# A change to a kernel

A Trainium2 kernel in raw Bass. Each change is traced through the code before it is run; then its result is given, and at the end why.

## The inputs

From the reference program:

~~~python
D_MODEL = 1024
BATCH = 1
SEQ = 512
DEPTH = 4
N_MIXERS = 3
EXPAND = 2
D_INNER = EXPAND * D_MODEL
POOL_WINDOWS = (2, 4, 8, 16)
N_POOL_GROUPS = len(POOL_WINDOWS)
POOL_GROUP = D_INNER // N_POOL_GROUPS
CONV_WIDTH = 3
N_HEADS = 16
QK_NOPE_DIM = 128
QK_ROPE_DIM = 64
V_HEAD_DIM = D_INNER // N_HEADS
Q_LORA_RANK = 384
KV_LORA_RANK = 256
MLA_IN_DIM = Q_LORA_RANK + KV_LORA_RANK + QK_ROPE_DIM + D_INNER
ATTN_SCALE = (QK_NOPE_DIM + QK_ROPE_DIM) ** -0.5
ROPE_BASE = 10000.0
Q_BLOCK = 128
NORM_EPS = 1e-6
MAX_POS_OFFSET = 1024
N_POOL = (DEPTH + 2) // 3
N_CONV = (DEPTH + 1) // 3
N_MLA = DEPTH // 3
DEPTH_2 = 1
HEAD_DIM = 64
SWA_HEADS = 4
SWA_KV_HEADS = 2
SWA_WINDOW = 128
SWA_BLOCK = 128
MOBA_HEADS = 4
MOBA_BLOCK = 256
MOBA_TOPK = 3
MOBA_QCHUNK = 64
DN_HEADS = 4
DN_HEAD_DIM = 128
DN_CONV = 4
DN_CHUNK = 64
D_FF = 2816
FFN_CONV = 3
NEG_INF = -1e30
SWA_Q = SWA_HEADS * HEAD_DIM
SWA_KV = SWA_KV_HEADS * HEAD_DIM
MOBA_W = MOBA_HEADS * HEAD_DIM
def setup_inputs(seed=0):
    out = dict(first_inputs(seed))
    for name, value in second_inputs(seed + 1).items():
        if name != "x":
            out[name + "_2"] = value
    return out
def setup_inputs(seed=0):
    import zlib
    import numpy as np
    out = dict(_drawn_inputs(seed))
    spreads = {}
    factors = {'mla_norm': 8.0,
     'mla_q_norm': 8.0,
     'mla_kv_norm': 8.0,
     'swa_sinks_2': 64.0,
     'ffn_conv_b_2': 3.436}
    for name, (base, spread) in spreads.items():
        noise = np.random.default_rng([zlib.crc32(name.encode()), seed]).standard_normal(out[name].shape)
        drawn = base * np.exp(spread * noise) if base else spread * noise
        out[name] = __import__('jax').numpy.asarray(drawn.astype(out[name].dtype))
    for name, factor in factors.items():
        out[name] = (out[name] * factor).astype(out[name].dtype)
    return out
~~~

## The kernel

This version passes the check below. Parts that the changes do not touch are left out, as marked.

~~~python
import concourse.bass as bass
import concourse.mybir as mybir
from contextlib import ExitStack
F32 = mybir.dt.float32
F32R = mybir.dt.float32r
I32 = mybir.dt.int32
ALU = mybir.AluOpType
ACT = mybir.ActivationFunctionType
AX = mybir.AxisListType
P = 128
S = 512
D = 1024
# ... lines 13 to 33 left out
RING = 4
# ... lines 35 to 59 left out
HEAD_PAIRS = 8
def up_tiles():
    tiles, units, held = [], 0, 0
    def add(kind, ends):
# ... lines 64 to 66 left out
        tiles.append((kind, units if ends else None, held))
    for p in range(HEAD_PAIRS):
        for kind, ends in (("q0", 1), ("q1", 1), ("rope", 1), ("k0", 0), ("swap", 0), ("k1", 1)):
            add(kind, ends)
        for blk in range(4 if p == 0 else 2 if p < HEAD_PAIRS - 1 else 0):
            add("v", 2 if blk == (3 if p == 0 else 1) else 0)
    return tiles
UP_TILES = up_tiles()
UPS_OF_PAIR = [i for i, (kind, _, _) in enumerate(UP_TILES) if kind == "q0"]
UP_UNITS = max(u for _, u, _ in UP_TILES if u)
# ... lines 77 to 89 left out
class Steps:
    def __init__(self, names):
        self.names, self.value = names, {name: n + 1 for n, name in enumerate(names)}
        assert len(self.value) == len(names)
        self.made = 0
    def next(self, name):
        assert self.names[self.made] == name, (self.names[self.made], name)
        self.made += 1
        return self.made
    def __getitem__(self, name):
        return self.value[name]
FRONT = ("z0", "v0", "v1", "v2", "v3", "z1", "k0", "k1", "k2", "z2", "k3", "ba", "q0", "q1", "z3", "q2", "q3")
# ... lines 102 to 112 left out
def mixer_steps():
# ... lines 114 to 129 left out
    def turned(k):
        pe.append(("t", k))
        act.append(("pc", k))
    def valued(k):
        if k >= 0:
            pe.append(("pv", k))
            act.append(("mc", k))
# ... lines 137 to 183 left out
def program(nc, x_in, stream, params_in, consts_in, consts2_in, pos_in, out, phases):
    ctx = ExitStack()
    with ctx:
        def sb(name, shape, dt=F32, on=ctx):
            return on.enter_context(nc.sbuf_tensor(name, shape, dt))
        def sem(name):
            return ctx.enter_context(nc.semaphore(name))
# ... lines 191 to 197 left out
        late = ExitStack()
# ... lines 199 to 204 left out
        late.close()
        late = ExitStack()
# ... lines 207 to 209 left out
        late.close()
        late = ExitStack()
        v_heads = sb("v_heads", [P, 2, 4, S], F32, late)
        pr = sb("pr", [P, 2, 2, S], F32, late)
        pt = sb("pt", [P, 2, 2, S], F32, late)
        late.close()
        xh = sb("xh", [P, DT, S], F32R)
        xl = sb("xl", [P, DT, S], F32R)
        w_stage = sb("w_stage", [P, RING, S])
        w_hi = sb("w_hi", [P, RING, S], F32R)
        w_lo = sb("w_lo", [P, RING, S], F32R)
        stat_over = ExitStack()
        bias_b = sb("bias_b", [P, 4, S], F32, stat_over)
        stat_over.close()
        stat_over = ExitStack()
# ... lines 225 to 230 stand in the diff
        sq = sb("sq", [P, 2, S])
        ssum = sb("ssum", [P, S])
        cs = sb("cs", [P, S])
        ssum_gain = cs
        prod = sb("prod", [P, S])
        r_final = prod
        spare = ExitStack()
        act_l = sb("act_l", [P, FT, S], F32R, spare)
        act_h = sb("act_h", [P, FT, S], F32R, spare)
        zone = ExitStack()
        upad = sb("upad", [P, 2, PAD + S], F32, zone)
        wsum = sb("wsum", [P, S], F32, zone)
        z4 = sb("z4", [P, 4, S], F32, zone)
        zone.close()
        zone = ExitStack()
# ... lines 246 to 250 left out
        zone.close()
        zone = ExitStack()
        gpad = sb("gpad", [P, 2, 2 + S], F32, zone)
        yg = sb("yg", [P, 2, S], F32, zone)
        y = sb("y", [P, DT, S], F32, zone)
        zone.close()
        spare.close()
        over = ExitStack()
        lat = sb("lat", [P, 5, S], F32, over)
        pos_i = sb("pos_i", [P, S], I32, over)
        turns_i = sb("turns_i", [P, S], I32, over)
        turns = sb("turns", [P, S], F32, over)
        angle = sb("angle", [P, 2, S], F32, over)
        tk = sb("tk", [P, S], F32, over)
        rlat = sb("rlat", [P, S], F32, over)
        sum_kv = sb("sum_kv", [P, S], F32, over)
# ... lines 267 to 281 stand in the diff
        kb, decay = mixed[:, 0:4, :], mixed[:, 4:8, :]
        zc = sb("zc", [P, 4, S], F32, over)
        qf = sb("qf", [P, 4, S], F32, over)
        a_q = sb("a_q", [P, 2, S], F32, over)
        raw = sb("raw", [P, S], F32, over)
        rows = sb("rows", [P, S], F32, over)
        a_kv = sb("a_kv", [P, 2, S], F32, over)
        b_v = sb("b_v", [P, 2, S], F32, over)
        reset = sb("reset", [P, S], F32, over)
        cy = sb("cy", [P, 2, S], F32, over)
        kf = sb("kf", [P, 4, S], F32, over)
        vf = sb("vf", [P, 4, S], F32, over)
        b_q = sb("b_q", [P, 2, S], F32, over)
        b_k = sb("b_k", [P, 2, S], F32, over)
        xt = sb("xt", [P, 4, 4, CHUNK], F32, over)
        sb("behind_xt", [P, 4, 4, CHUNK], F32, over)
        squares_over = ExitStack()
        squares8 = sb("squares8", [P, 8, S], F32, squares_over)
        squares_over.close()
# ... lines 301 to 316 left out
        over.close()
# ... lines 318 to 350 left out
        lath_done = sem("lath_done")
        extra_done = sem("extra_done")
        scores_done = sem("scores_done")
        bias_done = sem("bias_done")
        exp_done = sem("exp_done")
        probs_done = sem("probs_done")
        turned = sem("turned")
        pt_done = sem("pt_done")
        pv_done = sem("pv_done")
        og_done = sem("og_done")
        up_done = sem("up_done")
        up_taken = sem("up_taken")
        v_taken = sem("v_taken")
        sums_done = sem("sums_done")
        probs2_done = sem("probs2_done")
        k_rope_in = sem("k_rope_in")
# ... lines 367 to 372 stand in the diff
        conv_done = sem("conv_done")
        heads_in = sem("heads_in")
        pair_scaled = sem("pair_scaled")
        gated = sem("gated")
        x_scaled = sem("x_scaled")
        mix_pe, mix_dve, mix_act = sem("mix_pe"), sem("mix_dve"), sem("mix_act")
        PE_STEP, DVE_STEP, ACT_STEP = (Steps(names) for names in mixer_steps())
        def banks(i):
            return proj[:, i, :] if i < BANKS else aux[:, i - BANKS, :]
        def blocks_of(ap):
            return ap.rearrange("p (b k) -> p b k", k=P)
        def level(l):
            return consts2[:, l * CHUNK:l * CHUNK + CHUNK].unsqueeze(1).broadcast_to([P, 4, CHUNK])
        def head_bank(h, i):
            return (aux if i == 0 else proj)[:, h, :]
        def compact(ap):
# ... lines 389 to 403 left out
        def norm_bank(blk):
            return aux[:, 0, :] if blk % 2 else proj[:, SPARE_BANK, :]
        def update_bank(h):
            return proj[:, 2 + h, :] if h < 2 else aux[:, h - 2, :]
        def pair_heads(tl):
            return (tl, tl + 2) if tl < 2 else (2 * tl - 4, 2 * tl - 3)
        def bias_of(k, head):
            w = pair_of(k)[3]
            return bias_a[:, head, 2 * P - w:] if k < 8 else bias_b[:, head, 4 * P - w:]
        block = ctx.enter_context(nc.Block())
        def par(name, f):
            at = f + PARAMS[name]
            return params[:, bass.ds(at, 1)]
        def con(name, n=1, at=0):
            return consts[:, CONSTS[name] + at:CONSTS[name] + at + n]
        def split_after(n):
# ... lines 420 to 425 stand in the diff
            _, ends, held = UP_TILES[j]
            if ends is not None:
                eng.wait_ge(slot_free, first + ends + RING)
            else:
                eng.wait_ge(up_done, held)
        def up_free(eng, j):
            if j >= 2:
                before = [kind for kind, _, _ in UP_TILES[:j - 1]]
                of_v = before.count("v")
                if before[-1] == "v":
                    eng.wait_ge(v_taken, of_v)
                else:
                    eng.wait_ge(up_taken, len(before) - of_v)
        def score_banks(qb, w):
            return aux[:, 2 * (qb % 2):2 * (qb % 2) + 2, 0:w]
        def stat(kind, qb):
            at = 4 * kind + 2 * (qb % 2)
            return small[:, at:at + 2]
        MAXIMUM, BIAS, SUM, INVERSE = range(4)
        attention_unit = n_units(phases[:phases.index("mla")]) - RING + 2 * 22 if "mla" in phases else 0
# ... lines 446 to 448 left out
        def _(sp):
# ... lines 450 to 477 left out
        def _(pool):
            pool.memset(ones[:, :], 1.0).then_inc(stage_free, RING)
            def lo(i, s, first):
                pool.wait_ge(hi_done, i * RING + (first + s + 1))
                at = (first + s) % RING
                pool.tensor_tensor(w_lo[:, at, :], w_stage[:, at, :], w_hi[:, at, :].bitcast(F32),
                                   ALU.subtract).then_inc(stage_free, 1)
# ... lines 485 to 495 left out
            first = attention_unit + 10
# ... lines 497 to 526 left out
        def _(pe):
# ... lines 528 to 575 left out
            def project_out(k_tiles, per_tile, al_first):
                with Rolled(pe, DT // 4, {unit: 4 * per_tile, tile: 4}):
                    for t in range(4):
                        products(tile.n % BANKS, k_tiles, of_act, (lambda k: pe.wait_ge(al_done, al_first + k + 1)) if t == 0 else None)
# ... lines 580 to 588 left out
            def residual_sums():
# ... lines 590 to 595 left out
                for j, f in enumerate(RESIDUAL_ON_PE):
# ... lines 597 to 607 left out
            def latent_attention():
# ... lines 609 to 623 left out
                assert unit.n == attention_unit and tile.n % BANKS == 2
                ups = iter(range(len(UP_TILES)))
                def up(stationary_blocks, latent, at=0):
                    j = next(ups)
                    kind, ends, _ = UP_TILES[j]
# ... lines 629 to 632 left out
                    o, slot = up_bank(j), unit.n % RING
# ... lines 634 to 647 left out
                def swap_up():
                    j = next(ups)
                    up_free(pe, j)
                    pe.matmul(up_bank(j), con("swap", P), q_sin[:, :], start=True, stop=True).then_inc(up_done, 1)
                def v_up(blk, last):
                    j = next(ups)
                    up_free(pe, j)
                    pe.wait_ge(stage_free, unit.now(2 + RING))
                    o, toks = up_bank(j), slice(blk * P, blk * P + P)
                    for k in range(2):
                        slot = (unit.n + k) % RING
                        pe.matmul(o, lat_h[:, 3 + k, toks], w_hi[:, slot, :], start=(k == 0), stop=False)
                        pe.matmul(o, lat_l[:, 3 + k, toks], w_hi[:, slot, :], start=False, stop=False)
                        mm = pe.matmul(o, lat_h[:, 3 + k, toks], w_lo[:, slot, :], start=False, stop=(k == 1))
                        if last:
                            mm.then_inc(slot_free, 1)
                    if last:
                        unit.up(2)
                    else:
                        mm.then_inc(up_done, 1)
                def scores(p, qb):
                    n, w = 4 * p + qb, (qb + 1) * P
                    if qb == 0:
                        pe.wait_ge(up_taken, 6 * p + 6)
                        pe.wait_ge(q_rope_lo, 2 * p + 2)
                    if n >= 2:
# ... lines 674 to 680 stand in the diff
                    mm.then_inc(scores_done, 1)
                def turn(p, qb):
                    for h in (1, 0):
                        pe.wait_ge(probs2_done if h else probs_done, 4 * p + qb + 1)
                        for kb in range(qb + 1):
                            keys = slice(kb * P, kb * P + P)
                            mm = pe.transpose(score_banks(qb, S)[:, h, keys], pr[:, qb % 2, h, keys], con("ident", P))
                    mm.then_inc(turned, 1)
                def values(p, qb):
                    pe.wait_ge(pt_done, 4 * p + qb + 1)
                    if qb == 0:
                        pe.wait_ge(v_taken, 4 * (p // 2) + 4)
                        if p:
                            pe.wait_ge(og_done, 2 * p)
                        else:
                            pe.wait_ge(taken, tile.now() + BANKS)
# ... lines 697 to 727 left out
                for p in range(HEAD_PAIRS):
                    more = p < HEAD_PAIRS - 1
                    if p:
                        values(p - 1, 3)
                    if not more:
# ... lines 733 to 772 left out
            def made(ins, name):
                ins.then_inc(mix_pe, 1)
                PE_STEP.next(name)
# ... lines 776 to 799 left out
            def tiles(n):
                for _ in range(n):
# ... lines 802 to 850 left out
            def inverse():
# ... lines 852 to 872 left out
                for half in range(2):
                    for first in (0, 2):
                        pair = ((first, CHUNK * half), (first + 1, CHUNK - CHUNK * half))
                        for h, r in pair:
                            if half:
# ... lines 878 to 880 left out
                        for blk in range(4):
                            for h, r in pair:
# ... lines 883 to 885 left out
                                if blk == 3:
                                    made(mm, ("wt" if half else "wh", h))
# ... lines 888 to 895 left out
            def attend(k):
                _, qb, first, w = pair_of(k)
# ... lines 898 to 902 left out
                for t in range(2):
                    part = slice(64 * t, 64 * t + 64)
                    q, keys = (a_q[part, tl, :], a_kv[part, 0, :]) if tl < 2 else (b_q[part, tl - 2, :], b_k[part, tl - 2, :])
# ... lines 906 to 939 left out
            def turn_values_in(blk):
# ... lines 941 to 944 left out
                for i, v in enumerate((a_kv[:, 1, :], b_v[:, 0, :], b_v[:, 1, :])):
# ... lines 946 to 959 left out
            def values(k, outputs_read):
# ... lines 961 to 966 left out
                for kb_ in range(w // P):
                    for t, head in enumerate(pair_heads(tl)):
# ... lines 969 to 1055 left out
            for n, ph in enumerate(phases):
# ... lines 1057 to 1088 left out
        def _(act):
            unit, tile = Count(), Count()
            logs = Count()
            sqs, hs, stds, als, prods, silus, gates, xs = (Count() for _ in range(8))
            def his(n):
                for _ in range(n):
                    u = unit.n
                    pair = (u // 2) % 2
                    value = 16 * (u // RING + 1)
                    if unit.i is not None:
                        value = unit.i * (unit.per // RING * 16) + value
                    act.wait_ge(loaded[pair], value)
                    act.wait_ge(slot_free, unit.now(1))
                    act.activation(w_hi[:, u % RING, :], w_stage[:, u % RING, :], ACT.Copy).then_inc(hi_done, 1)
                    unit.up()
# ... lines 1104 to 1118 left out
            def deviation(ahead, twice=False):
                if ahead:
                    his(4)
                if twice:
# ... lines 1123 to 1131 left out
                    his(2)
# ... lines 1133 to 1139 left out
            def out_tiles(per_tile, gain, ahead, twice):
                act.preload_act_table_set(LOG_AND_EXP)
                with Rolled(act, DT // 4, {unit: 4 * per_tile, tile: 4, sqs: 8 if twice else 4, hs: 4 if gain else 0}) as i:
                    for t in range(4):
                        his(per_tile)
# ... lines 1145 to 1147 left out
            def grouped_out_tiles_of_y():
                for t in range(DT):
                    later = 1 if t >= TOGETHER else 0
                    his(2 * TOGETHER if t == 0 else later)
                    act.wait_ge(slot_free, unit.now(later))
                    square(proj[:, tile.n % BANKS, :])
                    his(later)
                    tile.up()
                deviation(False)
            def out_tiles_of_y(per_tile):
                act.preload_act_table_set(LOG_AND_EXP)
                with Rolled(act, DT // 4, {unit: 4 * per_tile, tile: 4, sqs: 4}):
                    for t in range(4):
                        his(per_tile - 1)
                        act.wait_ge(slot_free, unit.now(1))
                        square(proj[:, tile.n % BANKS, :])
                        his(1)
                        tile.up()
                deviation(False)
            def updated_tiles(gain, ahead):
                for f in range(DT):
# ... lines 1169 to 1171 left out
                    if ahead and f >= DT - 4:
                        his(1)
                deviation(False)
            def operand(slot, wait, value):
                act.wait_ge(wait, value)
                act.activation(act_h[:, slot, :], prod[:, :], ACT.Copy).then_inc(ah_done, 1)
            def latent_attention():
                act.dma_start(pos_i[:, :], pos_in).then_inc(pos_loaded, 16)
                for t in range(5):
                    his(2)
                    act.wait_ge(taken, tile.up() + BANKS)
                    square(lat[:, t, :])
                his(2)
# ... lines 1185 to 1189 left out
                his(2)
                for f in range(5):
                    if f in (1, 3):
                        his(2)
                    act.wait_ge(mul_done, f + 1)
                    gain_f = par("q_norm", f) if f < 3 else par("kv_norm", f - 3)
                    act.activation(lat_h[:, f, :], lat[:, f, :], ACT.Identity, scale=gain_f).then_inc(lath_done, 1)
                his(2)
                for t in range(IT):
                    if t >= 4:
                        his(2)
                    act.wait_ge(taken, tile.up() + BANKS)
                    act.activation(zs[:, t, :], zs[:, t, :], ACT.Silu).then_inc(silu_done, 1)
                    silus.up()
                    if t == 8:
                        for i, table in enumerate((cs, sn)):
                            act.wait_ge(angle_done, i + 1)
                            act.activation(table[:, :], angle[:, i, :], ACT.Sin).then_inc(cs_done, 1)
                    if t == 14:
                        act.wait_ge(k_rot_done, 1)
# ... lines 1210 to 1215 stand in the diff
                    act.activation(v_heads[:, quad % 2, blk, :], up_bank(j), ACT.Copy).then_inc(v_taken, 1)
                def expo(p, qb):
                    n, w = 4 * p + qb, (qb + 1) * P
                    act.wait_ge(bias_done, n + 1)
                    if n >= 2:
                        act.wait_ge(turned, n - 1)
                    for h in range(2):
                        e = act.activation(pr[:, qb % 2, h, 0:w], score_banks(qb, w)[:, h, :], ACT.Exp,
                                           bias=stat(BIAS, qb)[:, h:h + 1], scale=SCALE, accum_out=stat(SUM, qb)[:, h:h + 1])
                    e.then_inc(exp_done, 1)
                def copy_turned(p, qb):
                    n, w = 4 * p + qb, (qb + 1) * P
                    act.wait_ge(turned, n + 1)
                    if n >= 2:
                        act.wait_ge(pv_done, n - 1)
                    act.activation(pt[:, qb % 2, :, 0:w], score_banks(qb, w), ACT.Copy).then_inc(pt_done, 1)
                def rope_hi(p):
# ... lines 1233 to 1245 stand in the diff
                expo(0, 0)
                expo(0, 1)
                for p in range(HEAD_PAIRS):
                    more = p < HEAD_PAIRS - 1
                    if more:
# ... lines 1251 to 1259 stand in the diff
                        his(1)
                    expo(p, 3)
# ... lines 1262 to 1268 stand in the diff
                        take_v(p // 2 + 1, 2 * (p % 2) + 1)
                        his(2)
                    if more:
                        expo(p + 1, 0)
                        expo(p + 1, 1)
                heads_hi(HEAD_PAIRS - 1)
            def hybrid_mixer():
                act.dma_start(consts2[:, :], consts2_in).then_inc(consts2_loaded, 16)
                ins, convs = Count(), Count()
                def made(i, name):
                    i.then_inc(mix_act, 1)
                    act.wait_ge(mix_act, ACT_STEP.next(name))
                made(act.activation(nega[32:36, :], params[32:36, PARAMS["a_log"]:PARAMS["a_log"] + 1], ACT.Exp), "nega")
                made(act.activation(nega[32:36, :], nega[32:36, :], ACT.Copy, scale=-1.0), "minus")
                def conv_tile(to, square_to=None):
# ... lines 1284 to 1290 left out
                def front_tile(i):
                    kind, h = FRONT[i][0], int(FRONT[i][1]) if FRONT[i] != "ba" else 0
                    if kind == "z":
                        act.wait_ge(taken, tile.now() - 1 + BANKS)
                        made(act.activation(zc[:, h, :], zc[:, h, :], ACT.Silu), ("zs", h))
                    elif kind == "v":
                        conv_tile(vf[:, h, :])
                    elif kind == "k":
                        conv_tile(kf[:, h, :], squares8[:, h, :])
                    elif kind == "q":
                        conv_tile(qf[:, h, :], squares8[:, 4 + h, :])
                for i in range(len(FRONT)):
                    his(FIRST_HIS[i] if i < len(FIRST_HIS) else 2)
# ... lines 1304 to 1309 left out
                def his_of(tiles):
                    his(2 * tiles)
# ... lines 1312 to 1340 left out
                for h in HEADS:
                    act.wait_ge(mix_pe, PE_STEP["vt", h])
                    for blk in range(4):
                        ins = act.activation(vbeta[:, h, blk, :], head_bank(h, 0)[:, blk * P:blk * P + P], ACT.Copy,
# ... lines 1345 to 1347 left out
                for h in HEADS:
                    act.wait_ge(mix_dve, DVE_STEP["kbe", h])
                    for blk in range(4):
                        ins = act.activation(kdec[:, h, blk, :], head_bank(h, 0)[:, blk * P:blk * P + P], ACT.Copy,
# ... lines 1352 to 1354 left out
                for h in HEADS:
                    act.wait_ge(mix_pe, PE_STEP["x1", h])
                    made(act.activation(x_mat[:, h, :, :], compact(head_bank(h, 0)), ACT.Copy), ("xc", h))
# ... lines 1358 to 1361 left out
                for l in range(1, LEVELS):
                    for h in HEADS:
                        act.wait_ge(mix_pe, PE_STEP[f"y{l}", h])
                        made(act.activation(y_mat[:, h, :, :], compact(head_bank(h, 1)), ACT.Copy), (f"yc{l}", h))
# ... lines 1366 to 1368 left out
                    for i in range(2 * l - 2, 2 * l) if l <= BIASES // 2 else ():
# ... lines 1370 to 1373 left out
                        made(act.activation(to, dist, ACT.Copy, scale=-slope), ("fill", i))
                for h in HEADS:
                    act.wait_ge(mix_pe, PE_STEP["wt", h])
                    made(act.activation(vf[:, h, :], head_bank(h, 0), ACT.Copy, scale=-1.0), ("nw", h))
                def values_in(blk):
                    act.wait_ge(mix_pe, PE_STEP["av", blk])
                    made(act.activation(v_tok[:, blk, :, :], blocks_of(aux[:, 2 + blk % 2, 0:3 * P]), ACT.Copy), ("avc", blk))
# ... lines 1381 to 1394 left out
                def turned(k):
                    w = pair_of(k)[3]
                    act.wait_ge(mix_pe, PE_STEP["t", k])
                    made(act.activation(probs_t[:, k % 2, :, 0:w], aux[:, 2:4, 0:w], ACT.Copy), ("pc", k))
                def outputs_in(c):
                    act.wait_ge(mix_pe, PE_STEP["o", c])
                    made(act.activation(mixed[:, 4:8, c * CHUNK:c * CHUNK + CHUNK],
                                        aux[:, 1, 0:4 * CHUNK].rearrange("p (h k) -> p h k", k=CHUNK), ACT.Copy), ("oc", c))
                def valued(k):
# ... lines 1404 to 1407 left out
                    made(act.activation(mixed[:, tl, qb * P:qb * P + P], aux[:, 1, 2 * P:3 * P], ACT.Copy), ("mc", k))
                    if qb == 3 and tl < 3:
                        hi_of_mixed(tl)
                def hi_of_mixed(k):
                    act.activation(act_h[:, k, :], mixed[:, k, :], ACT.Copy).then_inc(ah_done, 1)
# ... lines 1413 to 1459 left out
            for f in range(DT):
                act.wait_ge(x_loaded[f if f < 2 else f // 2 + 1], 16)
                operand_hi(f, NORM_OF[phases[0]])
                if f < 4:
                    his(1)
# ... lines 1465 to 1467 left out
            for f in range(DT):
                square(x[:, f, :])
                if f % 2:
                    his(1)
            act.wait_ge(consts_loaded, 32)
            deviation(False)
            for n, ph in enumerate(phases):
# ... lines 1475 to 1477 left out
                if ph.startswith("pool"):
                    with Rolled(act, 4, {unit: 8, tile: 4, prods: 4}) as g:
                        for t in range(4):
                            his(2)
# ... lines 1482 to 1484 left out
                    def gates_and_groups(g, per_gate):
                        for t in range(4):
                            his(per_gate)
# ... lines 1488 to 1490 left out
                        for t in range(4):
                            his(1)
# ... lines 1493 to 1498 left out
                if ph == "conv":
                    with Rolled(act, IT, {unit: 8, tile: 4, silus: 1, prods: 1}) as f:
                        his(8)
# ... lines 1502 to 1515 left out
                if ph == "ffn":
                    def gated(f, ahead_of_gate=2, ahead_of_product=2):
                        his(ahead_of_gate)
                        for t, at in enumerate((f, f + FT)):
# ... lines 1520 to 1525 left out
                        his(ahead_of_product)
# ... lines 1527 to 1535 left out
                    for j, f in enumerate(RESIDUAL_ON_PE):
                        act.wait_ge(residual_made, j + 1)
                        act.activation(x[:, f, :], aux[:, 1 + j % 3, :], ACT.Copy).then_inc(residual_copied, 1)
        @block.vector
        def _(dve):
            unit, tile, step = Count(), Count(), Count()
            sqs, hs, stds, prods, als, silus, gates, xs = (Count() for _ in range(8))
# ... lines 1543 to 1552 left out
            def add_square(total=ssum):
                dve.wait_ge(sq_done, sqs.up())
                dve.tensor_tensor(total[:, :], total[:, :], sq[:, (sqs.n - 1) % 2, :], ALU.add).then_inc(ssum_done, 1)
# ... lines 1556 to 1562 left out
            def operand_lo(f, gain, twice=False):
                dve.wait_ge(xh_done, hs.up())
                dve.scalar_tensor_tensor(xl[:, f, :], x[:, f, :], gain_both[:, bass.ds(f, 1)] if twice else par(gain, f),
                                         xh[:, f, :].bitcast(F32), ALU.mult, ALU.subtract).then_inc(xl_done, 1)
            def deviation(twice=False):
                if twice:
                    dve.scalar_tensor_tensor(ssum_gain[:, :], ssum[:, :], EPS, ssum_gain[:, :],
                                             ALU.mult, ALU.add).then_inc(both_done, 1)
# ... lines 1571 to 1580 left out
            def out_tiles(per_tile, gain, twice):
# ... lines 1582 to 1585 left out
                with Rolled(dve, DT // 4, {unit: 4 * per_tile, tile: 4, sqs: 8 if twice else 4, hs: 4 if gain else 0}) as i:
                    for t in range(4):
                        f = i * 4 + t
                        take(dve.tensor_tensor(x[:, f, :], bank(per_tile), x[:, f, :], ALU.add))
# ... lines 1590 to 1612 left out
            def add_normed(gain):
# ... lines 1614 to 1616 left out
                def added(f):
                    if f < DT:
                        dve.tensor_tensor(x[:, f, :], x[:, f, :], y[:, f, :], ALU.add).then_inc(x_done, 1)
# ... lines 1620 to 1636 left out
            def rest(slot):
                als.up()
                dve.wait_ge(ah_done, als.now())
                dve.tensor_tensor(act_l[:, slot, :], prod[:, :], act_h[:, slot, :].bitcast(F32),
                                  ALU.subtract).then_inc(al_done, 1)
                dve.wait_ge(al_done, als.now())
            def angles(i):
# ... lines 1644 to 1648 left out
                link(dve.tensor_scalar(turns_i[:, :], angle[:, i, :], phase, 1.0 / TWO_PI, ALU.add, ALU.mult))
                link(dve.tensor_copy(turns[:, :], turns_i[:, :]))
                for part in TWO_PI_PARTS:
                    link(dve.scalar_tensor_tensor(angle[:, i, :], turns[:, :], -part, angle[:, i, :], ALU.mult, ALU.add))
                link(dve.tensor_scalar(angle[:, i, :], angle[:, i, :], phase, 3.1415925, ALU.add, ALU.min))
                dve.tensor_scalar(angle[:, i, :], angle[:, i, :], -3.1415925, None, ALU.max).then_inc(angle_done, 1)
                dve.wait_ge(angle_done, i + 1)
            def latent_attention():
                for t in range(5):
# ... lines 1658 to 1662 left out
                    else:
                        dve.tensor_tensor(total[:, :], total[:, :], sq[:, (sqs.n - 1) % 2, :], ALU.add).then_inc(ssum_done, 1)
# ... lines 1665 to 1669 left out
                for part, fs in enumerate((range(3), range(3, 5))):
                    stds.up()
                    dve.wait_ge(std_done, stds.n)
                    link(dve.reciprocal(rlat[:, :], (std_kv if part else std)[:, :]))
# ... lines 1674 to 1677 left out
                for f in range(5):
                    gain_f = par("q_norm", f) if f < 3 else par("kv_norm", f - 3)
                    dve.wait_ge(lath_done, f + 1)
                    dve.scalar_tensor_tensor(lat_l[:, f, :], lat[:, f, :], gain_f, lat_h[:, f, :].bitcast(F32),
                                             ALU.mult, ALU.subtract).then_inc(lat_done, 1)
                for t in range(IT):
# ... lines 1684 to 1686 left out
                    if t == 9:
                        dve.wait_ge(cs_done, 2)
                        link(dve.tensor_tensor(k_rot[:, :], tk[:, :], cs[:, :], ALU.mult))
                        dve.tensor_tensor(q_sin[:, :], tk[:, :], sn[:, :], ALU.mult).then_inc(k_rope_in, 1)
                        dve.wait_ge(k_rope_in, 1)
                    if t == 13:
                        dve.wait_ge(extra_done, 1)
                        dve.tensor_tensor(k_rot[:, :], k_rot[:, :], aux[:, 2, :], ALU.add).then_inc(k_rot_done, 1)
                        dve.wait_ge(k_rot_done, 1)
                    if t == 15:
                        dve.wait_ge(k_rope_hi, 1)
                        dve.tensor_tensor(k_rope_l[:, :], k_rot[:, :], k_rope_h[:, :].bitcast(F32),
                                          ALU.subtract).then_inc(k_rope_lo, 1)
                assert unit.n == attention_unit
                ups, taken_ups = iter([j for j, (kind, _, _) in enumerate(UP_TILES) if kind != "v"]), Count()
                def took(ins):
                    ins.then_inc(up_taken, 1)
                    dve.wait_ge(up_taken, taken_ups.up())
                def next_up():
                    j = next(ups)
# ... lines 1707 to 1727 stand in the diff
                    diagonal = score_banks(qb, w)[:, :, qb * P:w]
                    link(dve.tensor_tensor(diagonal, diagonal, con("causal", P).unsqueeze(1).broadcast_to([P, 2, P]), ALU.add))
                    link(dve.tensor_reduce(stat(MAXIMUM, qb), score_banks(qb, w), AX.X, ALU.max))
                    dve.tensor_scalar(stat(BIAS, qb), stat(MAXIMUM, qb), -SCALE, None, ALU.mult).then_inc(bias_done, 1)
                def normalise(p, qb):
                    n, w = 4 * p + qb, (qb + 1) * P
                    dve.wait_ge(exp_done, n + 1)
                    if n >= 2:
                        dve.wait_ge(probs_done, n - 1)
                    dve.reciprocal(stat(INVERSE, qb), stat(SUM, qb)).then_inc(sums_done, 1)
                    dve.wait_ge(sums_done, n + 1)
                    dve.tensor_scalar(pr[:, qb % 2, 1, 0:w], pr[:, qb % 2, 1, 0:w], stat(INVERSE, qb)[:, 1:2], None,
                                      ALU.mult).then_inc(probs2_done, 1)
                def gated_heads(p):
                    dve.wait_ge(pv_done, 4 * p + 4)
# ... lines 1743 to 1745 left out
                def heads_lo(p):
                    for h in range(2):
                        als.up()
                        dve.wait_ge(ah_done, als.now())
                        dve.tensor_tensor(act_l[:, 2 * p + h, :], og[:, h, :], act_h[:, 2 * p + h, :].bitcast(F32),
                                          ALU.subtract).then_inc(al_done, 1)
# ... lines 1752 to 1762 left out
                for p in range(HEAD_PAIRS):
                    more = p < HEAD_PAIRS - 1
# ... lines 1765 to 1768 left out
                    if more:
# ... lines 1770 to 1775 left out
                    if more:
                        take_rope(p + 1)
                    row_max(p, 3)
                    if more:
                        take_k(p + 1, 0)
                    normalise(p, 3)
                    if more:
# ... lines 1783 to 1790 left out
            def hybrid_mixer():
                link(dve.memset(cpad[:, 0:3], 0.0))
                convs = Count()
                def conv_tile(f):
# ... lines 1795 to 1801 left out
                    for k in (1, 2, 3):
                        ins = dve.scalar_tensor_tensor(y_, cpad[:, k:k + S], par("dn_conv", f + 12 * k), y_, ALU.mult, ALU.add)
# ... lines 1804 to 1807 left out
                def made(ins, name):
                    ins.then_inc(mix_dve, 1)
                    dve.wait_ge(mix_dve, DVE_STEP.next(name))
                for name in FRONT:
                    if name == "ba":
                        take(dve.tensor_tensor(raw[:, :], bank(2), rstd[:, :], ALU.mult))
                        link(dve.tensor_scalar(raw[32:36, :], raw[32:36, :],
                                               params[32:36, PARAMS["dt_bias"]:PARAMS["dt_bias"] + 1], None, ALU.add))
# ... lines 1816 to 1826 left out
                rest_tiles = iter([(a_q, 0, 0.125), (a_q, 1, 0.125), (a_kv, 0, 1.0), (a_kv, 1, 1.0), (b_q, 0, 0.125),
                                   (b_q, 1, 0.125), (b_k, 0, 1.0), (b_k, 1, 1.0), (b_v, 0, 1.0), (b_v, 1, 1.0)])
                def take_tile():
                    to, i, scale = next(rest_tiles)
# ... lines 1831 to 1843 left out
                made(dve.tensor_scalar(rows[0:4, :], raw[0:4, :], 0.5, 0.5, ALU.mult, ALU.add), "beta")
                dve.wait_ge(mix_act, ACT_STEP["ln"])
                link(dve.scalar_tensor_tensor(raw[32:36, :], raw[32:36, :], 0.0, absy[32:36, :], ALU.max, ALU.subtract))
                link(dve.tensor_scalar(raw[32:36, :], raw[32:36, :], LN2, nega[32:36, :], ALU.add, ALU.mult))
                link(dve.tensor_tensor_scan(rows[32:36, :], reset[32:36, :], raw[32:36, :], 0.0, ALU.mult, ALU.add))
# ... lines 1849 to 1861 left out
                made(dve.tensor_tensor(ckd[:, :, :], cols[:, :, 64:68], cols[:, :, 32:36], ALU.subtract), "cd")
# ... lines 1863 to 1871 left out
                for h in HEADS:
                    dve.wait_ge(mix_pe, PE_STEP["bg", h])
                    link(dve.tensor_tensor(decay_of(h), compact(head_bank(h, 0)),
                                           cols[:, :, 32 + h:33 + h].broadcast_to([P, 4, CHUNK]), ALU.subtract))
                    made(dve.tensor_tensor(decay_of(h), decay_of(h), mask_t, ALU.add), ("dt", h))
# ... lines 1877 to 1887 left out
                for h in HEADS:
# ... lines 1889 to 1891 left out
                    made(dve.scalar_tensor_tensor(xt[:, h, :, :], xt[:, h, :, :], -1.0, ident_c, ALU.mult, ALU.add), ("xt0", h))
# ... lines 1893 to 1902 left out
                for l in range(1, LEVELS):
# ... lines 1904 to 1907 left out
                    for h in HEADS:
                        dve.wait_ge(mix_pe, PE_STEP[f"p{l}", h])
                        if l < LEVELS - 1:
                            link(dve.tensor_tensor(x_mat[:, h, :, :], x_mat[:, h, :, :], compact(head_bank(h, 1)),
                                                   ALU.subtract))
                        made(dve.tensor_tensor(xt[:, h, :, :], xt[:, h, :, :], compact(head_bank(h, 0)),
                                               ALU.subtract), (f"xt{l}", h))
                dve.wait_ge(std_done, stds.n)
                def scale_of(k):
                    sums = soft[:, k % 2, 1, :]
                    dve.wait_ge(mix_act, ACT_STEP["ex", k])
                    if k < 8:
                        link(dve.tensor_tensor(sums, sums, soft[:, k % 2, 2, :], ALU.add))
                    made(dve.reciprocal(sums, sums), ("rs", k))
                def maxima(k):
                    tl, w = k // 4, pair_of(k)[3]
                    dve.wait_ge(mix_pe, PE_STEP["s", k])
                    for t, head in enumerate(pair_heads(tl)):
                        scores = pair_scores(k)[:, t, :]
                        ins = dve.tensor_tensor_reduce(scores, scores, bias_of(k, head), -1.0,
                                                       less_sinks[:, 2 * tl + t:2 * tl + t + 1] if tl < 2 else 3e38,
                                                       ALU.add, ALU.min, soft[:, k % 2, 0, t:t + 1])
                    made(ins, ("mx", k))
                def lo_of_mixed(k):
                    als.up()
                    dve.wait_ge(ah_done, als.now())
                    dve.tensor_tensor(act_l[:, k, :], mixed[:, k, :], act_h[:, k, :].bitcast(F32),
                                      ALU.subtract).then_inc(al_done, 1)
# ... lines 1936 to 1939 left out
                def update_state(c):
                    dve.wait_ge(mix_pe, PE_STEP["su", c])
                    for h in HEADS:
                        if c:
                            ins = dve.scalar_tensor_tensor(state[:, h, :], state[:, h, :], egl[:, h, c:c + 1],
                                                           aux[:, 0, h * P:h * P + P], ALU.mult, ALU.add)
# ... lines 1946 to 1956 left out
                for c in range(1, CHUNKS):
# ... lines 1958 to 1961 left out
                    made(dve.tensor_tensor(blocks_of(vnew[r:r + CHUNK, :]), blocks_of(aux[r:r + CHUNK, 0, :]),
                                           vbeta[r:r + CHUNK, :, c // 2, :], ALU.add), ("vn", c))
# ... lines 1964 to 1997 left out
            for n, ph in enumerate(phases):
# ... lines 1999 to 2002 left out
                if ph.startswith("pool"):
                    link(dve.memset(upad[:, :, 0:PAD], 0.0))
                    for g, w in enumerate(WINDOWS):
                        for t in range(4):
                            u = upad[:, t % 2, :]
                            take(dve.tensor_tensor(u[:, PAD:PAD + S], bank(2), rstd[:, :], ALU.mult))
                            link(dve.tensor_tensor_scan(wsum[:, :], u[:, PAD:PAD + S], u[:, PAD - w:PAD - w + S],
                                                        0.0, ALU.add, ALU.subtract))
                            link(dve.tensor_tensor(wsum[:, 0:PAD], wsum[:, 0:PAD], con("poolfix", PAD, PAD * g),
                                                   ALU.mult))
                            dve.scalar_tensor_tensor(prod[:, :], wsum[:, :], 1.0 / w, u[:, PAD:PAD + S],
                                                     ALU.mult, ALU.subtract).then_inc(prod_done, 1)
# ... lines 2015 to 2026 left out
                if ph == "conv":
                    link(dve.memset(qpad[:, 0:2], 0.0))
                    with Rolled(dve, IT, {unit: 8, tile: 4, silus: 1, als: 1, prods: 1, step: 5}) as f:
# ... lines 2030 to 2033 left out
                        for k in (1, 2):
                            link(dve.scalar_tensor_tensor(yb[:, :], qpad[:, k:k + S], par("conv_w", f + IT * k),
                                                          yb[:, :], ALU.mult, ALU.add))
# ... lines 2037 to 2052 left out
                if ph == "ffn":
                    link(dve.memset(gpad[:, :, 0:2], 0.0))
                    def other_taps(t, f):
                        dve.wait_ge(tap_done, taps.up())
                        link(dve.scalar_tensor_tensor(yg[:, t, :], gpad[:, t, 1:1 + S], par("ffn_conv_w", f + 2 * FT),
                                                      yg[:, t, :], ALU.mult, ALU.add))
                        return dve.scalar_tensor_tensor(yg[:, t, :], gpad[:, t, 2:2 + S],
                                                        par("ffn_conv_w", f + 4 * FT), yg[:, t, :], ALU.mult, ALU.add)
# ... lines 2061 to 2082 left out
def weight_blocks(a, phase):
    import numpy as np
    out = []
    def tile(w, cols, pad=None):
        ks = w.shape[0] // P
        for k in range(ks):
            out.append(w[k * P:(k + 1) * P, cols:cols + P])
        for _ in range((-ks) % 4 if pad is None else pad):
            out.append(np.zeros((P, P), np.float32))
# ... lines 2092 to 2103 left out
    if phase == "conv":
        w_in = a["conv_w_in"][0]
        for f in range(IT):
            for part in (1, 2, 0, 3):
                tile(w_in, part * DI + f * P)
        for f in range(DT):
            tile(a["conv_w_out"][0], f * P)
    if phase == "mla":
# ... lines 2112 to 2121 left out
        def values_up(quad):
            for k in range(2):
                for h in range(4 * quad, 4 * quad + 4):
                    out.append(kv_up[k * P:(k + 1) * P, 256 * h + P:256 * h + 2 * P])
# ... lines 2126 to 2173 left out
def pack(a, phases):
# ... lines 2175 to 2199 left out
    for g, w in enumerate(WINDOWS):
# ... lines 2201 to 2226 left out
def kernel(**inputs):
# ... lines 2228 to 2234 left out
    aps = {n: nc.dram_tensor(n, v.shape, mb.dt.from_np(v.dtype), kind="ExternalInput").ap() for n, v in arrays.items()}
    out = nc.dram_tensor("out", (P, DT, S), F32, kind="ExternalOutput").ap()
# ... lines 2237 to 2239 left out
~~~

## The check

Each version is built for the chip and then run in the instruction-level simulator with its race detector on. The run must end, and the outputs must be finite and agree with the reference within bounds. A version can fail by a data race, a semaphore race, a deadlock, NaN or inf, wrong values, a read of memory that it has not written, or a refusal by the build. The simulator fills memory that was never written with NaN and refuses most reads of bytes that still belong to an earlier tile. The race detector takes semaphore waits and drains, with what follows from them, as order. Queue order serves between TensorE's matmuls and transposes, except in the row-tile case below; on another engine it does not order a compute instruction's write after an earlier compute instruction's read, whatever the distance. It also counts as data races, when nothing orders them, two engines on one PSUM bank and 32-partition quadrant, reads included; two matmuls from different row tiles of one tiling mode into one bank and quadrant; and two Pool instructions in which different Q7 cores both read or both write the same 16 partitions, the cores being counted from each operand's start partition. A wait on an engine's compute instruction covers its earlier compute instructions. Most reads of SBUF or PSUM bytes last written under another tensor's name are refused, padding included.

## Change 1, to the kernel above

~~~diff
--- before.py
+++ after.py
@@ -225,6 +225,8 @@
         q_rope = sb("q_rope", [P, 2, S], F32R, stat_over)
         k_rope_h = sb("k_rope_h", [P, S], F32R, stat_over)
         k_rope_l = sb("k_rope_l", [P, S], F32R, stat_over)
+        sb("sums_and_cosines", [P, 2, S], F32, stat_over)
+        q_odd = [sb("q_odd0", [P, S], F32R, stat_over)]
         stat_over.close()
         rstd = sb("rstd", [P, S])
         std = sb("std", [P, S])
@@ -267,15 +269,20 @@
         std_kv = sb("std_kv", [P, S], F32, over)
         sb("low_parts", [P, IT - 14, S], F32, over)
         lat_h = sb("lat_h", [P, 5, S], F32R, over)
-        k_rot = sb("k_rot", [P, S], F32, over)
+        turned_over = ExitStack()
+        k_rot = sb("k_rot", [P, S], F32, turned_over)
+        turned_over.close()
+        q_odd.append(sb("q_odd1", [P, S], F32R, over))
         zs = sb("zs", [P, IT, S], F32, over)
         lat_l = sb("lat_l", [P, 5, S], F32R, over)
         q_sin = sb("q_sin", [P, S], F32, over)
-        qn = sb("qn", [P, 2, 2, S], F32, over)
-        kn = sb("kn", [P, 2, 2, S], F32, over)
-        qr = sb("qr", [P, 2, S], F32, over)
+        q_even = sb("q_even", [P, 2, 2, S], F32R, over)
+        k_parts = sb("k_parts", [P, 2, 2, S], F32R, over)
+        qr = sb("qr", [P, S], F32, over)
+        q_odd.append(sb("q_odd2", [P, S], F32R, over))
         sn = sb("sn", [P, S], F32, over)
         og = sb("og", [P, 2, S], F32, over)
+        q_odd.append(sb("q_odd3", [P, S], F32R, over))
         over.close()
         over = ExitStack()
         mixed = sb("mixed", [P, DT, S], F32, over)
@@ -367,6 +374,7 @@
         k_rot_done = sem("k_rot_done")
         k_rope_hi, k_rope_lo = sem("k_rope_hi"), sem("k_rope_lo")
         q_rope_hi, q_rope_lo = sem("q_rope_hi"), sem("q_rope_lo")
+        q_high, k_high = sem("q_high"), sem("k_high")
         ready = sem("ready")
         dve_step = sem("dve_step")
         consts2_loaded = sem("consts2_loaded")
@@ -420,6 +428,9 @@
             return n + 1 < len(phases)
         def two_norms(n):
             return phases[n + 1] == "mixer"
+        HIGH, LOW = range(2)
+        def q_part(p, h, part):
+            return q_odd[2 * part + h][:, :] if p % 2 else q_even[:, part, h, :]
         def up_bank(j):
             return proj[:, 2 + j % 2, :]
         def up_ready(eng, j, first):
@@ -674,7 +685,10 @@
                         pe.wait_ge(pt_done, n - 1)
                     q = slice(qb * P, w)
                     for h in range(2):
-                        pe.matmul(score_banks(qb, w)[:, h, :], qn[:, p % 2, h, q], kn[:, p % 2, h, 0:w], start=True, stop=False)
+                        o, q_h, q_l = score_banks(qb, w)[:, h, :], q_part(p, h, HIGH), q_part(p, h, LOW)
+                        pe.matmul(o, q_h[:, q], k_parts[:, HIGH, h, 0:w], start=True, stop=False)
+                        pe.matmul(o, q_h[:, q], k_parts[:, LOW, h, 0:w], start=False, stop=False)
+                        pe.matmul(o, q_l[:, q], k_parts[:, HIGH, h, 0:w], start=False, stop=False)
                     for h in range(2):
                         pe.matmul(score_banks(qb, w)[:, h, :], q_rope[:, h, q], k_rope_h[:, 0:w], start=False, stop=False)
                         mm = pe.matmul(score_banks(qb, w)[:, h, :], q_rope[:, h, q], k_rope_l[:, 0:w], start=False, stop=True)
@@ -1210,6 +1224,16 @@
                         act.activation(k_rope_h[:, :], k_rot[:, :], ACT.Copy).then_inc(k_rope_hi, 1)
                 assert unit.n == attention_unit + 4
                 v_tiles = iter([j for j, (kind, _, _) in enumerate(UP_TILES) if kind == "v"])
+                q_tiles = iter([j for j, (kind, _, _) in enumerate(UP_TILES) if kind in ("q0", "q1")])
+                k_tiles = iter([j for j, (kind, _, _) in enumerate(UP_TILES) if kind in ("k0", "k1")])
+                def q_hi(p, h):
+                    j = next(q_tiles)
+                    up_ready(act, j, attention_unit)
+                    act.activation(q_part(p, h, HIGH), up_bank(j), ACT.Copy).then_inc(q_high, 1)
+                def k_hi(h):
+                    j = next(k_tiles)
+                    up_ready(act, j, attention_unit)
+                    act.activation(k_parts[:, HIGH, h, :], up_bank(j), ACT.Copy).then_inc(k_high, 1)
                 def take_v(quad, blk):
                     j = next(v_tiles)
                     up_ready(act, j, attention_unit)
@@ -1233,13 +1257,17 @@
                     act.wait_ge(up_taken, 6 * p + 5)
                     for h in range(2):
                         half = slice(64 * h, 64 * h + 64)
-                        act.activation(q_rope[half, h, :], qr[half, p % 2, :], ACT.Copy).then_inc(q_rope_hi, 1)
+                        act.activation(q_rope[half, h, :], qr[half, :], ACT.Copy).then_inc(q_rope_hi, 1)
                 def heads_hi(p):
                     for h in range(2):
                         act.wait_ge(og_done, 2 * p + h + 1)
                         act.activation(act_h[:, 2 * p + h, :], og[:, h, :], ACT.Copy).then_inc(ah_done, 1)
+                q_hi(0, 0)
+                q_hi(0, 1)
                 his(4)
+                k_hi(0)
                 rope_hi(0)
+                k_hi(1)
                 for blk in range(4):
                     take_v(0, blk)
                 his(2)
@@ -1251,9 +1279,12 @@
                         his(1)
                     if p:
                         heads_hi(p - 1)
+                    if more:
+                        q_hi(p + 1, 0)
                     copy_turned(p, 0)
                     if more:
                         his(1)
+                        q_hi(p + 1, 1)
                     copy_turned(p, 1)
                     expo(p, 2)
                     if more:
@@ -1262,7 +1293,9 @@
                     copy_turned(p, 2)
                     if more:
                         his(1)
+                        k_hi(0)
                         rope_hi(p + 1)
+                        k_hi(1)
                     copy_turned(p, 3)
                     if p < HEAD_PAIRS - 2:
                         take_v(p // 2 + 1, 2 * (p % 2))
@@ -1707,21 +1740,25 @@
                     up_ready(dve, j, attention_unit)
                     return up_bank(j)
                 def take_q(p, h):
-                    took(dve.tensor_copy(qn[:, p % 2, h, :], next_up()))
+                    b = next_up()
+                    dve.wait_ge(q_high, 2 * p + h + 1)
+                    took(dve.tensor_tensor(q_part(p, h, LOW), b, q_part(p, h, HIGH).bitcast(F32), ALU.subtract))
                 def take_rope(p):
                     b = next_up()
                     link(dve.tensor_tensor(q_sin[:, :], b, sn[:, :], ALU.mult))
-                    took(dve.tensor_tensor(qr[:, p % 2, :], b, cs[:, :], ALU.mult))
+                    took(dve.tensor_tensor(qr[:, :], b, cs[:, :], ALU.mult))
                 def take_swap(p):
-                    took(dve.tensor_tensor(qr[:, p % 2, :], qr[:, p % 2, :], next_up(), ALU.add))
+                    took(dve.tensor_tensor(qr[:, :], qr[:, :], next_up(), ALU.add))
                 def rope_lo(p):
                     dve.wait_ge(q_rope_hi, 2 * p + 2)
                     for h in range(2):
                         mine, other = slice(64 * h, 64 * h + 64), slice(64 - 64 * h, 128 - 64 * h)
-                        dve.tensor_tensor(q_rope[other, h, :], qr[mine, p % 2, :], q_rope[mine, h, :].bitcast(F32),
+                        dve.tensor_tensor(q_rope[other, h, :], qr[mine, :], q_rope[mine, h, :].bitcast(F32),
                                           ALU.subtract).then_inc(q_rope_lo, 1)
                 def take_k(p, h):
-                    took(dve.tensor_copy(kn[:, p % 2, h, :], next_up()))
+                    b = next_up()
+                    dve.wait_ge(k_high, 2 * p + h + 1)
+                    took(dve.tensor_tensor(k_parts[:, LOW, h, :], b, k_parts[:, HIGH, h, :].bitcast(F32), ALU.subtract))
                 def row_max(p, qb):
                     w = (qb + 1) * P
                     dve.wait_ge(scores_done, 4 * p + qb + 1)
~~~

### Trace

1. Hunks in order.
 - Hunk 1: adds `sums_and_cosines` [P,2,S] and `q_odd0` to the overlay closed before `rstd`.
 - Hunk 2: closes `k_rot` early and lays `q_odd1` over it; `qn`/`kn` become `q_even`/`k_parts` in F32R; `qr` halves to [P,S]; adds `q_odd2` and `q_odd3`.
 - Hunk 3: adds semaphores `q_high`, `k_high`.
 - Hunk 4: adds `q_part`, choosing `q_odd[2*part+h]` for odd p, else `q_even`.
 - Hunk 5: the scores use three F32R products per head.
 - Hunk 6: adds `q_hi`, `k_hi` on ScalarE.
 - Hunk 7: drops the p index of `qr` in `rope_hi`, and places `q_hi(0,0)`, `q_hi(0,1)` before `his(4)` and `k_hi(0)`, `k_hi(1)` after it.
 - Hunks 8 and 9: put `q_hi(p+1,·)` and `k_hi(·)` in the pair loop.
 - Hunk 10: `take_q`, `take_k` on VectorE wait on `q_high`/`k_high` and subtract; `qr` loses its index.

2. Overlay, hunk 1. After `stat_over.close()`, the 2 KiB rows run `rstd`, `std`, `sq` (2), `ssum`, `cs`, `prod`. The closed overlay runs `q_rope` (2), `k_rope_h`, `k_rope_l`, `sums_and_cosines` (2), `q_odd0`. Therefore `q_odd0` lies on `prod`, and the pad skips `ssum` and `cs`. Does `take_rope` still see `cs`? Yes: nothing writes the pad. The printed attention code does not use `prod`.

3. Overlay, hunk 2, in rows from the start of `act_l`. `lat` 0–4, `pos_i` 5, `turns_i` 6, `turns` 7, `angle` 8–9, `tk` 10, `rlat` 11, `sum_kv` 12, `std_kv` 13, `low_parts` 14–15, `lat_h` 16–20, `k_rot` and `q_odd1` 21, `zs` 22–37, `lat_l` 38–42, `q_sin` 43, `q_even` 44–47, `k_parts` 48–51, `qr` 52, `q_odd2` 53, `sn` 54, `og` 55–56, `q_odd3` 57. `act_l[:, 2*p+h]` reaches row 15 only, so row 21 is free of it. The last read of `k_rot` is VectorE's `k_rope_l` at t == 15; the first write of `q_odd1` is `q_hi(1,1)`, after `expo(0,0)` has waited on `bias_done`, which VectorE increments later. ScalarE's own earlier read of `k_rot` is ordered by VectorE's wait on `k_rope_hi` and that same return. Closed. The overlay grows by one row; several other allocations are in omitted lines, so the total cannot be formed.

4. Operand legality, hunks 5, 6, 10. ScalarE copies PSUM to an F32R SBUF tensor. VectorE's subtraction has one PSUM input and one SBUF input; the Trainium skill's PSUM page allows at most one PSUM tensor input. The three products are high·high, high·low, low·high, and the first has `start=True`; the rope products end the group. Each head uses its own bank. Closed.

5. Do ScalarE and VectorE read one up bank at once? `take_q` waits `q_high >= 2*p+h+1`, and the increments come in order 1, 2, 3, …, from one engine. VectorE begins only after ScalarE's read of that bank is complete, and `up_taken` releases the bank afterwards. Closed against collision. The price is that `up_taken` now depends on ScalarE's progress, which needs the queue order followed by hand.

6. Units of pair 0 from `up_tiles()`: j=0 `q0` ends at 1, j=1 `q1` at 2, j=2 `rope` at 3, j=3 `k0` None, j=4 `swap` None, j=5 `k1` at 4, then four `v` tiles with the last at 6. With A = `attention_unit`, `up_ready` declares k1 ready at `slot_free >= A + 4 + RING` = A+8.

7. ScalarE's order at the start. The assertion gives `unit.n == attention_unit + 4`. `q_hi(0,0)` waits `slot_free >= A+5` and `q_hi(0,1)` waits A+6. Both weight units are already high-converted, and q0 and q1 need no earlier up tile taken (`if j >= 2`). Both pass.
 Next comes `his(4)`, each trip containing `act.wait_ge(slot_free, unit.now(1))`. `v_up` uses `unit.now(2 + RING)` for two units past the present one, so `now(k)` is n+k. The four waits are A+5, A+6, A+7, A+8. The fourth is exactly the threshold at which k1's matmuls are complete. That fits the ring: unit A+7 takes the slot of unit A+3, the one shared by k0 and k1.

8. Can k1 complete before `his(4)` ends? For j=5, `up_free` takes `UP_TILES[:4]`, whose last kind is `k0`, so it asks `up_taken >= 4`. The body of `up` is partly omitted, but j=5 and j=3 share `proj[:, 3, :]`, so k1 cannot overwrite k0's bank before k0 is taken; `up_free` is the function printed for this, and `swap_up` and `v_up` call it.
 The `up_taken` increments run in `UP_TILES` order through `next_up()`: q0 1, q1 2, rope 3, k0 4. `take_k(0,0)` now holds `dve.wait_ge(k_high, 1)` before that fourth increment.

9. Who raises `k_high` to 1? Only `k_hi(0)`, which stands behind `his(4)` in ScalarE's stream. Does ScalarE get past the wait out of order? The Trainium skill's PSUM page gives ScalarE a strict FIFO queue, so no. The circle is: ScalarE's fourth `his` needs k1's `slot_free` (A+8); k1 needs `up_taken` 4; VectorE needs `k_high` 1; `k_high` needs ScalarE past that `his`. In the old code `take_k` was a plain copy with no ScalarE wait, so VectorE reached `up_taken` 4 unaided and `his(4)` passed.

10. Could initial values of `slot_free` loosen this? No: both thresholds are on the same semaphore with the same number, A+8. Reaching it earlier would make `up_ready` for k1 untrue as well.

11. The loop repeats the shape. After the start ScalarE would stand at A+10. For p=0 the four single `his(1)` calls would be units A+10 to A+13; the fourth waits `slot_free >= A+14`, which is k1 of pair 1 (ends 10, plus RING), while `k_hi(0)` follows it. Later pairs have six units each, hence the same alignment. The run stops before this.

12. `qr` with one slot: `take_rope(p+1)` overwrites after `rope_lo(p)` on VectorE and `rope_hi(p)` on ScalarE. VectorE waits on `q_rope_hi`, covering ScalarE's read; the position of `rope_lo` is in omitted lines. At most this is a possible hazard later than step 9.

13. Ranking: the circular wait is met in pair 0 on every schedule, before any score is computed. The space total is unresolved but nothing printed shows an overflow. The forecast is a hang with ScalarE on `slot_free`, TensorE on `up_taken` and VectorE on `k_high`.

Verdict before the run: it deadlocks (chance of passing: 4 in 100).

### Result

The version deadlocked.

~~~text
DeadlockException: Deadlock detected!
simulate(): machine quiescent with 16 timeline(s) still parked — deadlock:
  core 0 I-11892: parked on SemWait { wait: SyncWait { sync_type: semaphore, id: 160, ant_name: Some("k_high"), wait_mode: sem_ge_imm, wait_value: Some(1), wait_reg: None }, receive_overhead_ns: 7 }
  core 0 I-126: parked on SemWait { wait: SyncWait { sync_type: semaphore, id: 111, ant_name: Some("hi_done"), wait_mode: sem_ge_reg, wait_value: None, wait_reg: Some("Pool_tmp_123") }, receive_overhead_ns: 35 }
  core 0 I-14320: parked on SemWait { wait: SyncWait { sync_type: semaphore, id: 110, ant_name: Some("stage_free"), wait_mode: sem_ge_reg, wait_value: None, wait_reg: Some("SP_tmp_76") }, receive_overhead_ns: 0 }
  core 0 I-2199: parked on SemWait { wait: SyncWait { sync_type: semaphore, id: 149, ant_name: Some("up_taken"), wait_mode: sem_ge_imm, wait_value: Some(4), wait_reg: None }, receive_overhead_ns: 12 }
  core 0 I-8501: parked on SemWait { wait: SyncWait { sync_type: semaphore, id: 112, ant_name: Some("slot_free"), wait_mode: sem_ge_imm, wait_value: Some(324), wait_reg: None }, receive_overhead_ns: 8 }
[cut]
~~~

## Trying a fix

Step 9 found it; the message shows VectorE at `k_high` 1, TensorE at `up_taken` 4 and ScalarE at `slot_free` 324, the A+8 of the fourth `his(4)` wait. Step 11's loop repeats it. `k_hi(0)` must precede the unit whose slot `k1` frees, at both places.

~~~diff
--- before.py
+++ after.py
@@ -1265,6 +1265,6 @@
                 q_hi(0, 0)
                 q_hi(0, 1)
+                k_hi(0)
                 his(4)
-                k_hi(0)
                 rope_hi(0)
                 k_hi(1)
@@ -1293,6 +1293,6 @@
                     copy_turned(p, 2)
                     if more:
+                        k_hi(0)
                         his(1)
-                        k_hi(0)
                         rope_hi(p + 1)
                         k_hi(1)
~~~

`k_hi(0)` needs only k0, whose weights are already converted; its increment lets VectorE take k0, then k1 frees the slot `his` wants. In the loop `expo(p, 3)` already orders the reuse of `k_parts` after the last scores. No allocation changes. The main risk is the left-out order of VectorE and TensorE around `q_hi`, `heads_hi` and `copy_turned(p, 2)`, where the first hang may hide another. Chance of passing: 68 in 100.

The patched version passed the check.

The patched version passes, so the circle is gone in the prologue and the pair loop; neither move was tested alone, and nothing was run on a chip. The patch cures the order of the waits and keeps every part of the change, giving up only the place ahead of `k_hi(0)` of the four conversions of `his(4)` in the prologue and of the fourth `his(1)` in the loop. The message names no engine for the three waits of the circle; the try assigns them from the code, and 324 as A+8 rests on the left-out `n_units`. The second hang feared behind left-out lines did not appear.

## Why change 1 failed

The deciding rule is ScalarE's strict FIFO queue: an evacuation that stands behind a parked conversion cannot run, even though its own bank is ready. Before the change `take_k` was a plain `tensor_copy` with no wait on ScalarE, so VectorE released k0's bank unaided and `his(4)` could pass. The Trainium skill's page on debugging hangs names unsatisfiable waits as a cause of hangs, so a chip would hang too (not run).

The trace in hindsight. The trace's forecast of a deadlock was right. Step 9 decided it, closing the circle that steps 7 and 8 had counted.

Step 11 is false in "Later pairs have six units each": pairs 1 to 6 have six, but pair 7 has no v tile and has four. Its k1 is still the fourth unit, so the alignment stands.

Step 8 rested on the omitted body of `up`; the parked `up_taken` wait supports it. Step 3's space total is settled, since the program was built and run. Step 12's doubt about the single `qr` rested on left-out lines; the patched version keeps `qr[:, :]`, and no race was reported there.

To carry over. When an instruction gains a wait on another in-order engine, check whether anything which that engine must pass first waits, directly or through other engines, for work that can only follow that instruction. Here it was a weight conversion's `slot_free` count, which only a matmul behind the evacuation could raise.
